# A change to a kernel

A Trainium2 kernel in raw Bass. Each change is traced through the code before it is run; then its result is given, and at the end why.

## The inputs

From the reference program:

~~~python
D_MODEL = 1024
BATCH = 1
SEQ = 512
DEPTH = 1
CTX_LEN = 256
GRID_W = 64
N_MIXERS = 2
EPS = 1e-6
N_MOD = 6
HG_EXPAND = 128
HG_HEADS = D_MODEL // HG_EXPAND
HG_DV = D_MODEL // HG_HEADS
HG_CHUNK = 64
N_HG_PROJ = 5
POOL_WINDOWS = (2, 4, 8, 16)
POOL_GROUPS = len(POOL_WINDOWS)
POOL_GDIM = D_MODEL // POOL_GROUPS
N_EXPERTS = 16
N_EXPERT_GROUPS = 4
EXPERTS_PER_GROUP = N_EXPERTS // N_EXPERT_GROUPS
TOP_K = 2
D_EXPERT = 256
DEPTH_2 = 2
CHUNK = 64
N_CONV_LAYERS = (DEPTH_2 + 1) // 2
N_GDN_LAYERS = DEPTH_2 // 2
CONV_WIDTH = 3
GDN_HEADS = 8
GDN_HEAD_DIM = D_MODEL // GDN_HEADS
GDN_QK_DIM = GDN_HEADS * GDN_HEAD_DIM
GDN_V_DIM = GDN_HEADS * GDN_HEAD_DIM
GDN_CONV_WIDTH = 4
GDN_IN_DIM = 2 * GDN_QK_DIM + 2 * GDN_V_DIM + 2 * GDN_HEADS
N_GROUPS = 8
EXPERTS_PER_GROUP_2 = 8
N_EXPERTS_2 = N_GROUPS * EXPERTS_PER_GROUP_2
D_EXPERT_2 = D_MODEL // 4
D_SHARED = D_MODEL // 2
MOE_BLOCK = 128
NORM_EPS = 1e-6
_drawn_inputs = setup_inputs
def setup_inputs(seed=0):
    out = dict(first_inputs(seed))
    for name, value in second_inputs(seed + 1).items():
        if name != "x":
            out[name + "_2"] = value
    return out
def setup_inputs(seed=0):
    import zlib
    import numpy as np
    out = dict(_drawn_inputs(seed))
    spreads = {}
    factors = {'ctx': 27.267,
     'c_ctx': 6.793,
     'hg_lb_bwd': 2.975,
     'gdn_norm_w_2': 14.11,
     'moe_group_b_2': 5.052,
     'moe_expert_b_2': 5.57,
     'hg_lb_fwd': 4.157}
    for name, (base, spread) in spreads.items():
        noise = np.random.default_rng([zlib.crc32(name.encode()), seed]).standard_normal(out[name].shape)
        drawn = base * np.exp(spread * noise) if base else spread * noise
        out[name] = __import__('jax').numpy.asarray(drawn.astype(out[name].dtype))
    for name, factor in factors.items():
        out[name] = (out[name] * factor).astype(out[name].dtype)
    return out
~~~

## The kernel

This version passes the check below. Parts that the changes do not touch are left out, as marked.

~~~python
F = 1024
NTOK = 512
NCTX = 256
EPS = 1e-6
class Dry:
    def __getattr__(self, name):
        return lambda *a, **k: self
    def __enter__(self):
        return self
    def __exit__(self, *a):
        return False
    def __gt__(self, other):
        return self
class Line:
    def __init__(self, name, sem, marks):
        self.name, self.sem, self.marks = name, sem, marks
    def begin(self, e):
        self.e, self.n, self.passed = e, 0, {}
    def mark(self, *label):
        self.n += 1
        if label:
            self.marks[label] = (self.sem, self.n)
        return self.sem, 1
    def here(self):
        return (self.sem, self.n)
    def end(self, name):
        self.marks["end", name, self.name] = self.here()
    def wait_ge(self, *marks):
        for m in marks:
            if m is not None and m[1] > self.passed.get(m[0], 0):
                self.e.wait_ge(m[0], m[1])
                self.passed[m[0]] = m[1]
# ... lines 33 to 39 left out
        self.sem, self.marks, self.n = sem, marks, 0
    def next(self, *label):
        self.n += 1
        if label:
            self.marks[label] = (self.sem, 16 * self.n)
        return self.sem, 16
# ... lines 46 to 52 left out
        self.which, self.held, self.n = list(which), held, 0
    def take(self, done):
        i = self.which[self.n % len(self.which)]
        self.n += 1
        before, self.held[i] = self.held.get(i), done
        return i, before
def program(nc, I, out):
# ... lines 60 to 65 left out
    i32 = mybir.dt.int32
# ... lines 67 to 73 left out
    def sem(name):
        return ctx.enter_context(nc.semaphore(name))
# ... lines 76 to 82 stand in the diff
                pass
    ring = sb("ring", [128, RINGN * 2048])
    ar = sb("arena", [128, 32256])
# ... lines 86 to 92 left out
    iota = sb("iota", [128, 128])
# ... lines 94 to 96 left out
    tile128 = sb("tile128", [128, 4])
# ... lines 98 to 107 left out
    def view(off, *shape):
        n = 1
        for s in shape:
            n *= s
        v = ar[:, off:off + n]
        if len(shape) == 1:
            return v
        names = "abcd"[:len(shape)]
        return v.rearrange(f"p ({' '.join(names)}) -> p {' '.join(names)}", **dict(zip(names, shape)))
    def part(off):
        return second[AR0 + off][:, :].rearrange("p (k n) -> p k n", k=8)
    def bc(a, *shape):
        return a.to_broadcast([a.shape[0], *shape])
    marks, bank_of, slot_of, pair_of = {}, {}, {}, {}
    state = {}
# ... lines 123 to 129 stand in the diff
    d_comb = [sem(f"d_comb{i}") for i in range(8)]
    d_over = [[sem(f"d_over{j}_{i}") for i in range(n)] for j, n in enumerate((7, 8, 8))]
    def at(*label):
        m = marks.get(label)
        if m is None and not state["dry"]:
            raise KeyError(label)
        return m
# ... lines 137 to 146 left out
    def banks(*which):
        return Turn(which, state["banks"])
    def slots(*which):
        return Turn(which, state["slots"])
    def meet(line, name):
        line.wait_ge(*(at("end", name, o) for o in ("pe", "ve", "ac", "gp") if o != line.name), line.here())
    def bank(*label):
        return PS[:, bank_of.get(label, 0), :]
    def take(turn, *label, done=None):
        bank_of[label], before = turn.take(done or ("ev", *label))
        if before:
            P.wait_ge(at(*before))
        return PS[:, bank_of[label], :]
    def mm(o, l, r, st, sp):
        return P.e.matmul(o, l, r, start=st, stop=sp)
# ... lines 162 to 167 left out
    def act(o, i, f, *label, **kw):
        A.wait_ge(A.here())
        A.e.activation(o, i, f, **kw).then_inc(*A.mark(*label))
    def tables():
        A.e.preload_act_table_set("natural_log_exp_and_others")
    def tt(o, a, b, op, *label):
        V.wait_ge(V.here())
        V.e.tensor_tensor(o, a, b, op).then_inc(*V.mark(*label))
    def ts(o, a, s1, s2, op0, op1, *label):
        V.wait_ge(V.here())
        if s2 is None:
            V.e.tensor_scalar(o, a, s1, None, op0).then_inc(*V.mark(*label))
        else:
            V.e.tensor_scalar(o, a, s1, s2, op0, op1).then_inc(*V.mark(*label))
    def stt(o, a, s, b, op0, op1, *label):
        V.wait_ge(V.here())
        V.e.scalar_tensor_tensor(o, a, s, b, op0, op1).then_inc(*V.mark(*label))
# ... lines 185 to 187 left out
    def cp(o, a, *label):
        V.wait_ge(V.here())
        V.e.tensor_copy(o, a).then_inc(*V.mark(*label))
    def recip(o, a, *label):
        V.wait_ge(V.here())
        V.e.reciprocal(o, a).then_inc(*V.mark(*label))
    def gtt(o, a, b, op, *label):
        G.wait_ge(G.here())
        G.e.tensor_tensor(o, a, b, op).then_inc(*G.mark(*label))
    def gcp(o, a, *label):
        G.wait_ge(G.here())
        G.e.tensor_copy(o, a).then_inc(*G.mark(*label))
    def fill(o, v, *label):
        G.wait_ge(G.here())
        G.e.memset(o, v).then_inc(*G.mark(*label))
    def sel(o, i, pattern, base, cm, *label, op=ALU.is_ge, fillv=0.0):
# ... lines 204 to 219 stand in the diff
        load(turn, src, 8, ("lo", *label), *label)
    def pair(*label):
        i = pair_of.get(label, 0)
        return [second[4 * 2048][:, (2 * i + j) * 2048:(2 * i + j + 1) * 2048].rearrange("p (k n) -> p k n", k=8) for j in range(2)]
    def high(done, *label):
        pair_of[label], before = state["pairs"]["turn"].take(done)
        A.wait_ge(at("ld", *label), at(*before) if before else None)
        act(pair(*label)[0], unit(*label), ACT.Copy, "hi", *label)
    def low(*label):
        hi, lo = pair(*label)
        V.wait_ge(at("ld", *label), at("hi", *label))
        tt(lo, unit(*label), hi.bitcast(f32), ALU.subtract, "lo", *label)
    def rsqrt(s, n, *label):
        act(s, s, ACT.Ln, scale=1.0 / n, bias=epsc[:, 0:1])
# ... lines 234 to 252 left out
    for name, src in (("gnorm", I["hg_gnorm"][0]), ("rb", I["router_b"]),
                      ("gb0", I["moe_group_b_2"][0]), ("eb0", I["moe_expert_b_2"][0]),
                      ("gb1", I["moe_group_b_2"][1]), ("eb1", I["moe_expert_b_2"][1]),
                      ("alog", I["gdn_a_log_2"][0]), ("dt", I["gdn_dt_bias_2"][0])):
# ... lines 257 to 270 left out
    xn_d = nc.dram_tensor("xn_d", (NTOK, F), f32, kind="Internal").ap()
# ... lines 272 to 306 left out
        G.e.iota(ioti, pattern=[[1, 128]], base=0, channel_multiplier=0).then_inc(*G.mark())
# ... lines 308 to 317 left out
    MODS = [(I["w_mod"][0], 0, 2, colA[:, BM:BM + 48], m1)]
# ... lines 319 to 323 left out
        which = MODS[n // 24][1]
# ... lines 325 to 342 left out
    def mod_ve(g):
        _, _, nv, bias, dest = MODS[g // 6]
# ... lines 345 to 355 left out
        for j, r, src in STAGED:
            S.e.dma_start(stage[r:r + src.shape[0], j, :], src).then_inc(*D("stage").next("ld", "stage"))
        turn = slots(*range(8))
        for n in range(8):
            mod_sp(n, turn)
        for o, src in ROWS:
            S.e.dma_start(o, src.partition_broadcast(128)).then_inc(*D("rows").next("ld", "rows"))
    def first_pe():
        turn = state["all"] = banks(0, 1, 2, 4, 5, 6, 7)
# ... lines 365 to 420 left out
    h2 = part(17408), part(23552)
# ... lines 422 to 426 left out
        turn = slots(0, 1)
        turn.n = 1
# ... lines 429 to 436 left out
        turn = state["all"]
# ... lines 438 to 488 left out
        act(lt, lt, ACT.Exp, scale=-1.0)
# ... lines 490 to 549 left out
        turn = slots(0, 4)
# ... lines 551 to 564 left out
        hi, lo = h2p[5]
# ... lines 566 to 581 left out
        hi, lo = h2p[7]
# ... lines 583 to 590 left out
        turn = state["body"]
# ... lines 592 to 631 left out
        for _ in proj_pe(0):
# ... lines 633 to 635 left out
        for _ in proj_pe(1):
# ... lines 637 to 663 left out
        label = ("hq", h) if key == "q" else ("h", it)
# ... lines 665 to 732 left out
        for _ in elem_ac(0):
# ... lines 734 to 761 left out
        label = ("hq", h) if key == "q" else ("h", it)
        V.wait_ge(at("ld", "h", key, h), at("hi", *label))
        hi, lo = h2p[slot]
# ... lines 765 to 821 left out
        before = None
# ... lines 823 to 848 left out
        for _ in elem_ve(0):
# ... lines 850 to 924 left out
        hi, lo = pair(name, u)
# ... lines 926 to 963 left out
        turn = slots(0, 1)
# ... lines 965 to 969 left out
        turn = slots(2, 3, 0)
# ... lines 971 to 982 left out
        turn = state["all"]
# ... lines 984 to 1060 left out
    def gate_gp():
# ... lines 1062 to 1064 left out
        G.wait_ge(G.here())
# ... lines 1066 to 1069 left out
        for i, a in enumerate(abm):
            G.e.dma_start(a.rearrange("p (s k) -> p s k", k=8), ab_d[i].rearrange("s (p k) -> p s k", p=128),
                          allow_slow_non_contiguous=True).then_inc(*D("abp").next("ld", "abp"))
    XN, H2T = view(4096, 4, F), view(8192, 8, 512)
    RT0 = 12288
    XG = [view(16384 + 1024 * i, F) for i in range(3)]
    XGT = [view(19456 + 1024 * i, 8, 128) for i in range(2)]
    SG = [view(21504 + 256 * i, 256) for i in range(2)]
# ... lines 1078 to 1083 stand in the diff
    RTY = view(31816, 64)
    FROW = view(27136, F)
    def square(src, c, *label):
        act(DIAG, src, ACT.Square, accum_out=rs[:, c:c + 1])
        rsqrt(rs[:, c:c + 1], F, *label)
    def norm_x(name, t):
        A.wait_ge(at("sq2", name, t))
        act(XN[:, t, :], x[:, t, :], ACT.Copy, "xn", name, t, scale=rs[:, 4 + t:5 + t])
    def norm_mixed_ve(name, t):
        V.wait_ge(at("sq2", name, t))
# ... lines 1094 to 1175 left out
    class Moe:
        def __init__(self, i, before, NE, ab_, weights, shared, gate_col, router):
# ... lines 1178 to 1189 left out
            tmp, NB, NOV = self.tmp, self.NB, self.NOV
# ... lines 1191 to 1199 left out
            if i == 0:
                self.L, self.t1, self.t2 = tmp(4, 16), tmp(16), tmp(16)
            else:
# ... lines 1203 to 1215 stand in the diff
            for s in shape:
                n *= s
            o = view(self.place, *shape)
            self.place += n
            assert self.place <= 14336
            return o
    MO = [Moe(0, "h", 16, abm[0], (I["moe_w_gate"][0], I["moe_w_up"][0], I["moe_w_down"][0]), None, m1[:, 40:48, 0], [I["router_w"]])]
# ... lines 1223 to 1226 left out
    def maybe(line, cond, body, *arrivals):
        n0, passed, a0 = line.n, dict(line.passed), [a.n for a in arrivals]
# ... lines 1229 to 1234 left out
        line.passed = passed
# ... lines 1236 to 1244 left out
    def router_sp(m):
        if m.i:
            S.wait_ge(at("ps", "L", m.i - 1))
        c = 0
        for src in m.router:
# ... lines 1250 to 1261 stand in the diff
                load(turn, m.weights[w][m.G_ * n + h].rearrange("(p k) n -> p k n", p=128), (8, 8, 2)[w], done_with(m, n, w), "m", m.i, n, w, h)
    def done_with(m, n, w):
        return ("ps", "down", m.i, n) if w == 2 else ("ps", "gu", m.i, n, w)
    def moe_load_more(m, turn, n, count):
        ring_ = [state["ring"][i] for i in range(8)]
        for w in range(3):
            for h in range(m.G_):
                j = m.G_ * (n - m.NS) + h
                wt, k = m.weights[w], (8, 8, 2)[w]
                def fetch():
                    src = None
                    if not state["dry"]:
                        e = S.e.value_load(m.eii[0:1, j:j + 1], min_val=0, max_val=m.NE - 1)
                        src = wt[bass.ds(e, 1)].rearrange("a (p k) n -> p (a k) n", p=128)
                    load(turn, src, k, done_with(m, n, w), "m", m.i, n, w, h)
                if h:
# ... lines 1278 to 1329 stand in the diff
        P.wait_ge(at("xg", m.i, n))
        for k in range(8):
            i = tr((ba, bb)[k // 4][:, (k % 4) * 128:(k % 4) * 128 + 128], XG[n % 3][:, k * 128:(k + 1) * 128])
        i.then_inc(*P.mark("ps", "turn", m.i, n))
    def gate_up_pe(m, n):
        turn = state["units"]
        b2 = take(turn, "gu", m.i, n, 0), take(turn, "gu", m.i, n, 1)
        P.wait_ge(at("ev", "ta", m.i, n), at("ev", "tb", m.i, n))
        for w, b in enumerate(b2):
            P.wait_ge(*(at("ld", "m", m.i, n, w, h) for h in range(m.G_)))
# ... lines 1340 to 1343 left out
            i.then_inc(*P.mark("ps", "gu", m.i, n, w))
    def hidden_pe(m, n):
        b = take(state["units"], "hid", m.i, n)
        P.wait_ge(at("ev", "gu", m.i, n, 1))
# ... lines 1348 to 1350 left out
    def down_pe(m, n):
        turn = state["units"]
        b2 = take(turn, "down", m.i, n, 0), take(turn, "down", m.i, n, 1)
        P.wait_ge(at("ev", "hid", m.i, n), *(at("ld", "m", m.i, n, 2, h) for h in range(m.G_)))
        us = [unit("m", m.i, n, 2, h, k=2) for h in range(m.G_)]
        for f, b in enumerate(b2):
            for k in range(2):
# ... lines 1358 to 1377 stand in the diff
                P.wait_ge(at("ld", "sd", m.i, 0), at("ld", "sd", m.i, 1), at("ev", "sh", m.i, 1, 1, 1))
                for k in range(4):
                    i = mm(b, SHA[:, k, t * 128:(t + 1) * 128], unit("sd", m.i, k // 2, k=2)[:, k % 2, n * 512:(n + 1) * 512], k == 0, k == 3)
                i.then_inc(*P.mark("ps", "sd", m.i, t, n))
# ... lines 1382 to 1389 left out
    def prep_ve(m, step):
# ... lines 1391 to 1393 left out
        else:
            b = bank("crow", m.i)
            V.wait_ge(at("ps", "crow", m.i))
            if m.i:
                rows_ = vec[:, m.place_b:m.place_b + 72]
# ... lines 1399 to 1403 left out
    def logits_pe(m, t):
        b = bank("L", m.i)
        P.wait_ge(at("ev", "h2T", m.i, t, 0), at("ev", "h2T", m.i, t, 1), at("wr", m.i))
# ... lines 1407 to 1409 left out
    def positions_pe(m):
# ... lines 1411 to 1415 left out
        mm(o[:, 1:5], onesb[:, :], M[:, 0:4], False, False)
        mm(o[:, 2:5], onesb[:, :], M[:, 0:3], False, False)
# ... lines 1418 to 1424 stand in the diff
        for n in range(8):
# ... lines 1426 to 1433 stand in the diff
            P.wait_ge(at("xn", m.before, t))
            for k in range(8):
                i = tr(b2[k // 4][:, (k % 4) * 128:(k % 4) * 128 + 128], XN[:, t, k * 128:(k + 1) * 128])
                if k % 4 == 3:
                    i.then_inc(*P.mark("ps", "h2T", m.i, t, k // 4))
            if t:
# ... lines 1440 to 1460 stand in the diff
                row_pe(DIAG, "frow", state["side"])
        count = count_of(m, P)
        hidden_pe(m, m.NS - 1)
# ... lines 1464 to 1474 stand in the diff
        V.wait_ge(at("ps", "turn", m.i, n), at("ps", "gu", m.i, n - 2, 1) if n > 1 else None)
        for k in range(4):
            ts(XGT[i][:, k, :], b[:, k * 128:(k + 1) * 128], m.ab[:, k:k + 1], m.ab[:, 8 + k:9 + k], ALU.mult, ALU.add, "ev", "ta", m.i, n)
    def gate_up_ve(m, n):
        V.wait_ge(at("ps", "gu", m.i, n, 1), at("ev", "gu", m.i, n, 0), at("ps", "hid", m.i, n - 2) if n > 1 else None)
        tt(AA[n % 2].rearrange("s (k p) -> s k p", k=2), SG[n % 2].rearrange("s (p k) -> s k p", k=2),
           bank("gu", m.i, n, 1)[:, 0:256].rearrange("s (p k) -> s k p", k=2), ALU.mult, "ev", "gu", m.i, n, 1)
    def hidden_ve(m, n):
# ... lines 1483 to 1503 stand in the diff
            yield
    BIG = 1024.0
    def first_max(a, n, g, oh, mx, cand, mn=None, label=()):
# ... lines 1507 to 1512 left out
    def one_hots(m, n):
        op3 = RTX[:, 0:4 * m.R].bitcast(bf16).rearrange("p (t k) -> p t k", k=m.R)
        oba = RTX[:, 512:512 + 8 * n].rearrange("p (t k) -> p t k", k=n)
        obp, obt = (RTX[:, o:o + 4 * n].bitcast(bf16).rearrange("p (t k) -> p t k", k=n) for o in (768, 896))
        return op3, oba, obp, obt
    f8 = lambda a: a.rearrange("p t n -> p (t n)")
# ... lines 1519 to 1522 left out
        hi = m.hh.bitcast(i32)
# ... lines 1524 to 1530 left out
    def unit_hots(m, n0, n1, *label):
        n = n1 - n0
        _, oba, obp, obt = one_hots(m, n)
        tt(oba, bc(iota[:, n0:n1].unsqueeze(1), 8, n), bc(f8(m.uu).unsqueeze(2), 8, n), ALU.is_equal)
        ts(obp, oba, tok1[:, 0:1], None, ALU.mult, None)
        wide = lambda a: a.rearrange("p (t m) k -> p t (m k)", m=2)
# ... lines 1537 to 1542 left out
    def index_ve(m, name, n0, n1, label):
        b = bank(name, m.i)[0:m.R, 0:n1 - n0]
# ... lines 1545 to 1550 stand in the diff
        V.wait_ge(at("ps", "L", m.i))
# ... lines 1552 to 1621 left out
    def more_places_ve(m, step):
        NE, NTH, NOV = m.NE, m.NTH, m.NOV
        if step == 0:
# ... lines 1625 to 1630 left out
            V.wait_ge(V.here())
# ... lines 1632 to 1636 left out
        elif step == 1:
            pp, ee, oo, bb, ff = m.pp, m.ee, m.oo, m.bb, m.ff
# ... lines 1639 to 1642 left out
            ts(ff, bb, 1.0, None, ALU.min, None)
            stt(oo, bb, float(NE - 1), oo, ALU.add, ALU.add)
# ... lines 1645 to 1663 stand in the diff
    def moe_ve(m):
        route_ve(m)
        gates_of_ve(m, 0)
        more_places_ve(m, 0)
# ... lines 1668 to 1707 stand in the diff
        V.wait_ge(at("ev", ("row", m.i), 1), at("ev", "frow", 1) if m.i == 0 else None)
        tiles_ve(mix, final if m.i == 0 else lambda t: post_ve(f"m{m.i}", t))
    def turn_ac(m, n):
        i, b = n % 2, bank("tb", m.i, n)
        A.wait_ge(at("ps", "turn", m.i, n), at("ps", "gu", m.i, n - 2, 1) if n > 1 else None)
        for k in range(4, 8):
            act(XGT[i][:, k, :], b[:, (k - 4) * 128:(k - 3) * 128], ACT.Identity, "ev", "tb", m.i, n, scale=m.ab[:, k:k + 1], bias=m.ab[:, 8 + k:9 + k])
    def gate_up_ac(m, n):
# ... lines 1716 to 1732 stand in the diff
        A.wait_ge(at("ps", "h2T", m.i, t, 1))
        act(H2T[:, 4:8, t * 128:(t + 1) * 128], bank("h2T", m.i, t, 1).rearrange("p (k s) -> p k s", s=128), ACT.Copy, "ev", "h2T", m.i, t, 1)
    def moe_ac(m):
        A.wait_ge(at("ld", "abp"))
# ... lines 1737 to 1747 left out
        more = shared_ac(m) if m.shared else iter(())
        turn_ac(m, 0)
        for n in range(m.NS):
            gate_up_ac(m, n)
            if n == m.NS - 1:
# ... lines 1753 to 1763 stand in the diff
            if n == 6 and m.i == 0:
# ... lines 1765 to 1774 left out
        if m.i == 0:
            A.wait_ge(at("w12", m.i))
            for t in range(4):
# ... lines 1778 to 1784 stand in the diff
            A.e.dma_start(out[0, t * 128:(t + 1) * 128, :], x[:, t, :]).then_inc(*D("out").next("out"))
        tiles_ac(name if m.i < 2 else None, first, (lambda t: again_ac(name, t)) if m.i < 2 else stored)
    def gather_gp(m, n):
        d = D(f"xg{n % 3}") if n < m.NS else state["over"][m.i][n - m.NS]
        G.wait_ge(at("idx" if n < m.NS else "idx2", m.i), at("xn_d", m.i), at("zx", m.i), at("ps", "turn", m.i, n - 3) if n > 2 else None)
# ... lines 1790 to 1793 left out
    def moe_gp(m):
        G.wait_ge(at(*m.after))
        fill(m.M[:, 4:5], 0.0, "mz", m.i)
        for o in XG:
# ... lines 1798 to 1810 stand in the diff
                out=m.ybuf[i], out_offset=None, in_=m.y_d, in_offset=bass.IndirectOffsetOnAxis(ap=m.yi[:, i // 2, i % 2:i % 2 + 1], axis=0),
                bounds_check=m.NY - 1, oob_is_err=False).then_inc(*state["comb"][i].next("comb", m.i, i))
# ... lines 1813 to 1829 left out
        turn = slots(0, 1, 2, 3)
# ... lines 1831 to 1835 left out
    def conv_pe():
        turn = state["all"]
        transposed2_pe(XN, "c0", turn, at("xn", "m0", 3))
        for n, (p, s) in enumerate(TODO):
            wp = pair("cv", n)
            P.wait_ge(at("hi", "cv", n), at("lo", "cv", n))
            b2 = take(turn, "cv", n, 0), take(turn, "cv", n, 1)
# ... lines 1843 to 1954 left out
    tok = lambda n: slice(64 * n, 64 * n + 64)
# ... lines 1956 to 1962 left out
        turn = state["all"]
# ... lines 1964 to 1974 left out
    def gates_pe():
        turn = state["all"]
# ... lines 1977 to 1985 left out
        for x_, (m, src) in enumerate(((mf, gg), (b64, gg), (ident, beta))):
            o = b[:, 32 * x_:32 * x_ + 32].rearrange("p (t c i) -> p t c i", c=2, i=4)
            for c in range(2):
                for g, hv in enumerate(HV):
                    i = mm(o[hv, :, c, :], m[:, 64 * c:64 * c + 64], src[:, :, 4 * g:4 * g + 4], True, True)
# ... lines 1991 to 1997 stand in the diff
        transposed2_ve(hG, "hG", abn[1][0], hGf)
# ... lines 1999 to 2040 left out
        act(g1, g1, ACT.Exp, scale=-1.0)
# ... lines 2042 to 2054 left out
        for _ in range(12):
# ... lines 2056 to 2058 left out
        for _ in range(8):
            next(N, None)
            next(U)
        for _ in N:
# ... lines 2063 to 2072 left out
        for _ in U:
# ... lines 2074 to 2123 left out
        turn, T = state["sol"], Ts[i % 2]
        bk2, bq = take(turn, "kk", i), take(turn, "qk", i)
        P.wait_ge(*(at("made", m, i) for m in range(4)))
        for b, s, label in ((bk2, 1, "kk"), (bq, 0, "qk")):
# ... lines 2128 to 2138 left out
        b, b2 = take(turn, "p2", i), take(turn, "p2t", i)
# ... lines 2140 to 2193 left out
        hi, lo = gparts[j % 2]
# ... lines 2195 to 2392 left out
        hi, lo = pair("go", u)
# ... lines 2394 to 2429 left out
        turn = state["all"] = banks(4, 5, 6, 7, 0, 1, 2, 3)
# ... lines 2431 to 2535 left out
    def gdn_sp():
# ... lines 2537 to 2544 left out
        turn = slots(3, 0)
        for u in range(1, 4):
            load2(turn, cols_of(w_out, 256 * u), "go", u)
        S.wait_ge(at("lo", "oT2", 1, 3))
        S.e.dma_start(x, x_d.rearrange("(t p) d -> p t d", p=128)).then_inc(*D("x2").next("ld", "x2"))
        state["slots"].update({s_: ("ps", "rc", 7, 1) for s_ in (1, 2)})
        state["slots"].update({s_: ("ps", "go", 3, 1) for s_ in (4, 5, 6, 7)})
    def sync(e):
# ... lines 2553 to 2557 left out
        gate_sp()
# ... lines 2559 to 2565 stand in the diff
        P.begin(e)
# ... lines 2567 to 2647 left out
~~~

## The check

Each version is built for the chip and then run in the instruction-level simulator with its race detector on. The run must end, and the outputs must be finite and agree with the reference within bounds. A version can fail by a data race, a semaphore race, a deadlock, NaN or inf, wrong values, a read of memory that it has not written, or a refusal by the build. The simulator fills memory that was never written with NaN and refuses most reads of bytes that still belong to an earlier tile.

## Change 1, to the kernel above

~~~diff
--- before.py
+++ after.py
@@ -76,7 +76,7 @@
     RINGN = 8
     second = {}
     AR0 = RINGN * 2048
-    for at_, n in ((2048, 2 * 2048), (6 * 2048 + 1024, 1024), (AR0 + 30976, 1024), (2 * 2048, 2 * 2048), (4 * 2048, 4 * 2048), *((AR0 + o, 4096) for o in (6144, 8192, 12288, 16384, 18432, 20480, 27136)),
+    for at_, n in ((2048, 2 * 2048), (6 * 2048 + 1024, 1024), (AR0 + 30976, 1024), (2 * 2048, 2 * 2048), (4 * 2048, 4 * 2048), (AR0 + 23040, 2048), (AR0 + 29184, 512), *((AR0 + o, 4096) for o in (6144, 8192, 12288, 16384, 18432, 20480, 27136)),
                    *((AR0 + o, 6144) for o in (0, 17408, 23552))):
         with nc.sbuf_tensor(f"before{at_}", [128, at_], f32):
             with nc.sbuf_tensor(f"second{at_}", [128, n], f32r) as second[at_]:
@@ -123,7 +123,7 @@
     P, V, A, G = (Line(n, sem(n + "_done"), marks) for n in ("pe", "ve", "ac", "gp"))
     S = Line("sp", None, marks)
     d_ring = [sem(f"d_ring{i}") for i in range(8)]
-    d_more = [sem(f"d_more{i}") for i in range(7)]
+    d_more = [sem(f"d_more{i}") for i in range(9)]
     names_of_loads = ("xc", "xl", "stage", "rows", "z0", "z1", "zq", "x", "wba", "x2", "router0", "router1", "router2",
                       "xn_d0", "xn_d1", "xn_d2", "y0", "y1", "xg0", "xg1", "xg2", "x_d", "out", "zero", "ab_d", "abp")
     d_sem = {n: sem("d_" + n) for n in names_of_loads}
@@ -204,16 +204,16 @@
         G.wait_ge(G.here())
         G.e.affine_select(out=o, in_=i, pattern=pattern, compare_op=op, fill=fillv,
                           base=base, channel_multiplier=cm).then_inc(*G.mark(*label))
-    EXTRA = {8: 14336, 9: 4096, 10: 6144, 11: 29768, 12: 23040, 13: 27136, 14: 25088}
-    def unit(*label, k=8):
+    EXTRA = {8: 14336, 9: 4096, 10: 6144, 11: 29768, 12: 23040, 13: 27136, 14: 25088, 15: 14336, 16: 15360}
+    def unit(*label, k=8, n=2048):
         s = slot_of.get(label, 0)
-        a = ring[:, s * 2048:(s + 1) * 2048] if s < RINGN else view(EXTRA[s], 2048)
+        a = ring[:, s * 2048:s * 2048 + n] if s < RINGN else view(EXTRA[s], n)
         return a.rearrange("p (k n) -> p k n", k=k)
-    def load(turn, src, k, done, *label):
+    def load(turn, src, k, done, *label, n=2048):
         slot_of[label], before = turn.take(done)
         if before:
             S.wait_ge(at(*before))
-        S.e.dma_start(unit(*label, k=k), src).then_inc(*state["ring"][slot_of[label]].next("ld", *label))
+        S.e.dma_start(unit(*label, k=k, n=n), src).then_inc(*state["ring"][slot_of[label]].next("ld", *label))
     def cols_of(w, c0):
         return w[:, c0:c0 + 256].rearrange("(k p) n -> p k n", p=128)
     def load2(turn, src, *label):
@@ -1078,6 +1078,8 @@
     AA = [view(22016 + 256 * i, 256) for i in range(2)]
     AT = [view(22528 + 256 * i, 2, 128) for i in range(2)]
     YB = [view(23040 + 1024 * i, F) for i in range(2)]
+    YP = [second[AR0 + 23040][:, 1024 * i:1024 * i + 1024] for i in range(2)]
+    WT = second[AR0 + 29184][:, :]
     GROW, DIAG = view(25088, F), view(26112, F)
     SHA = view(27136, 4, 512)
     RTX = view(29768, 2048)
@@ -1203,13 +1205,16 @@
                 self.gl, self.psel, self.sgate = tmp(4, 8), tmp(4), tmp(4)
             self.nov, self.ove, self.ovs, self.cn = (tmp(NE) for _ in range(4))
             self.pp, self.ee, self.oo, self.bb, self.ff, self.hh, self.rr, self.uu = (tmp(4, 2) for _ in range(8))
-            self.yi = tmp(4, 2).bitcast(i32)
+            if i == 0:
+                self.yi = tmp(4, 2).bitcast(i32)
+            else:
+                self.tokf, self.ws = tmp(NB, 4), tmp(NB)
             self.tz, self.idx = tmp(NB), tmp(NB).bitcast(i32)
             self.ei, self.eii, self.nvi = tmp(NOV), tmp(NOV).bitcast(i32), tmp(1).bitcast(i32)
             self.ybuf = [view(o + 1024 * j, F) for o, k in ((16384, 4), (14336, 2), (29768, 2)) for j in range(k)]
             self.bias = lbc[:, 0:self.NR]
             self.place_b = PLACE[f"gb{i - 1}"] if i else None
-            self.rate, self.row_at = (self.G_ + 1) // 2, 4 if i else 3
+            self.row_at = 10 if i else 3
             self.after = ("ps", {"h": "wo", "c": "co", "g": "go"}[before], 3, 1)
         def tmp(self, *shape):
             n = 1
@@ -1250,12 +1255,6 @@
             n = src.shape[1]
             S.e.dma_start(m.wr[:, :, c:c + n], src.rearrange("(p k) n -> p k n", p=128), allow_slow_non_contiguous=True).then_inc(*D(f"router{m.i}").next("router", m.i))
             c += n
-    def first_gates_sp(m, hs_):
-        free = {12: ("ps", "cv", 11, 1) if m.i == 1 else ("ps", "rc", 7, 1), 14: ("sq2", m.before, 3)}
-        free[13] = free[12]
-        for h in hs_:
-            state["slots"][12 + h] = free[12 + h]
-            load(slots(12 + h), m.weights[0][h].rearrange("(p k) n -> p k n", p=128), 8, done_with(m, 0, 0), "m", m.i, 0, 0, h)
     def moe_load(m, turn, n, ws, hs_=None):
         for w in ws:
             for h in hs_ or range(m.G_):
@@ -1278,52 +1277,63 @@
                     maybe(S, count > j, fetch, *ring_)
                 else:
                     fetch()
-    def shared_sp(m, n):
-        sgw, suw, sdw = m.shared
-        when = lambda k: n == k // m.rate
-        wide = lambda w, p: w[:, 256 * p:256 * p + 256].rearrange("(p k) n -> p k n", p=128)
-        down = lambda j: sdw[256 * j:256 * j + 256, :].rearrange("(k p) n -> p k n", p=128)
-        if n == -2:
-            state["slots"][8] = m.after
-            load(slots(8), wide(sgw, 0), 8, ("ps", "sh", m.i, 0, 1, 0), "sh", m.i, 0, 0)
-        if n == -1:
-            S.wait_ge(at("xn_d", m.i), at("ps", "h2T", m.i, 3, 1))
-            state["slots"][9] = state["slots"][10] = None
-            load(slots(9), wide(suw, 0), 8, ("ps", "sh", m.i, 0, 1, 1), "sh", m.i, 0, 1)
-            load(slots(10), wide(sgw, 1), 8, ("ps", "sh", m.i, 1, 1, 0), "sh", m.i, 1, 0)
-        if when(6):
-            load(slots(8), wide(suw, 1), 8, ("ps", "sh", m.i, 1, 1, 1), "sh", m.i, 1, 1)
-            state["slots"][11] = ("idx2", m.i)
-            load(slots(11), down(0), 2, ("ps", "sd", m.i, 3, 1), "sd", m.i, 0)
-        if when(8):
-            load(slots(9), down(1), 2, ("ps", "sd", m.i, 3, 1), "sd", m.i, 1)
+    def side_steps(n):
+        return 2 if n in (1, 3, 5, 12) else 1
+    def piece_sp(m, q):
+        p, w, h = q // 4, q // 2 % 2, q % 2
+        src = m.shared[w][:, 256 * p:256 * p + 256].rearrange("(p h k) n -> p h k n", h=2, k=4)[:, h]
+        load(slots(15 + h), src, 4, ("ps", "sh", m.i, p, w, h), "sh", m.i, p, w, h, n=1024)
+    def shared_down_sp(m, j):
+        load(slots((11, 8)[j]), m.shared[2][256 * j:256 * j + 256, :].rearrange("(k p) n -> p k n", p=128), 2, ("ps", "sd", m.i, 3, 1), "sd", m.i, j)
+    def expert_sp(m, turn, n, w, h):
+        load(turn, m.weights[w][m.G_ * n + h].rearrange("(p k) n -> p k n", p=128), 8, done_with(m, n, w), "m", m.i, n, w, h)
+    def begin_sp(m, turn):
+        free = ("ps", "cv", 11, 1) if m.i == 1 else ("ps", "rc", 7, 1)
+        state["slots"].update({12: free, 13: free, 14: ("sq2", m.before, 3), 15: m.after, 16: m.after, 9: None, 10: None})
+        expert_sp(m, slots(12), 0, 0, 0)
+        expert_sp(m, slots(13), 0, 0, 1)
+        for w, h in ((0, 2), (0, 3), (1, 0), (1, 1)):
+            expert_sp(m, turn, 0, w, h)
+        for q in range(2):
+            piece_sp(m, q)
+        for n, w, h in ((0, 1, 2), (0, 1, 3), (1, 0, 0), (1, 0, 1)):
+            expert_sp(m, turn, n, w, h)
+        S.wait_ge(at("xn_d", m.i), at("ps", "h2T", m.i, 3, 1))
+        expert_sp(m, slots(9), 1, 0, 2)
+        expert_sp(m, slots(10), 1, 0, 3)
+        expert_sp(m, slots(14), 1, 1, 0)
+        for q in range(2, 4):
+            piece_sp(m, q)
+        for h in range(1, 4):
+            expert_sp(m, turn, 1, 1, h)
     def moe_sp(m, turn):
         if m.shared:
-            first_gates_sp(m, (0, 1))
-            shared_sp(m, -2)
-            moe_load(m, turn, 0, (0,), (3,))
-            moe_load(m, turn, 0, (1,))
-            moe_load(m, turn, 1, (0,), (0, 1, 2))
-            first_gates_sp(m, (2,))
-            shared_sp(m, -1)
-            moe_load(m, turn, 1, (0,), (3,))
-            moe_load(m, turn, 1, (1,))
+            begin_sp(m, turn)
         else:
             moe_load(m, turn, 0, (0, 1))
             moe_load(m, turn, 1, (0, 1))
         for n in range(m.NS):
+            if m.shared and n in (2, 3, 4, 6):
+                piece_sp(m, {2: 4, 3: 5, 4: 6, 6: 7}[n])
+            if m.shared and n in (5, 9):
+                if n == 5:
+                    state["slots"][11] = ("tokf2", m.i)
+                else:
+                    state["slots"][8] = ("ps", "sh", m.i, 1, 1, 1)
+                shared_down_sp(m, n // 9)
             if n:
                 moe_load(m, turn, n - 1, (2,))
             if 0 < n < m.NS - 1:
                 moe_load(m, turn, n + 1, (0, 1))
-            if m.shared:
-                shared_sp(m, n)
             if n == 4 and m.i < 2:
                 router_sp(MO[m.i + 1])
         count = count_of(m, S)
         moe_load(m, turn, m.NS - 1, (2,))
         overflow(m, S, count, lambda n: moe_load_more(m, turn, n, count), *(state["ring"][i] for i in range(8)))
-        S.wait_ge(at("comb", m.i, 7))
+        if m.shared:
+            S.wait_ge(at("ps", "cm", m.i, m.NB - 1, 3, 1))
+        else:
+            S.wait_ge(at("comb", m.i, 7))
     def turn_pe(m, n):
         turn = state["units"]
         ba, bb = take(turn, "ta", m.i, n), take(turn, "tb", m.i, n)
@@ -1358,20 +1368,29 @@
                 for h in range(m.G_):
                     i = mm(b[m.hs2[h], :], AT[n % 2][:, k, m.hs2[h]], us[h][:, k, f * 512:(f + 1) * 512], k == 0, k == 1)
         i.then_inc(*P.mark("ps", "down", m.i, n))
+    def combine_pe(m, n):
+        P.wait_ge(at("W", m.i, n), at("ev", "down", m.i, n, 1))
+        for t in range(4):
+            for f in range(2):
+                b = take(state["units"], "cm", m.i, n, t, f)
+                for j in range(2):
+                    i = mm(b, WT[:, 128 * t:128 * t + 128], YP[j][:, 512 * f:512 * f + 512], j == 0, j == 1)
+                i.then_inc(*P.mark("ps", "cm", m.i, n, t, f))
     def shared_pe(m):
         turn = state["side"]
         for p in range(2):
-            for f in range(2):
-                for w in range(2):
-                    b, u = take(turn, "sh", m.i, p, f, w), unit("sh", m.i, p, w)
-                    P.wait_ge(at("ld", "sh", m.i, p, w))
-                    for k in range(8):
-                        P.wait_ge(at("h2", m.i, k))
-                        i = mm(b, u[:, k, f * 128:(f + 1) * 128], H2T[:, k, :], k == 0, k == 7)
-                        if k == 3:
-                            yield
-                    i.then_inc(*P.mark("ps", "sh", m.i, p, f, w))
-                    yield
+            for w in range(2):
+                b2 = [take(turn, "sh", m.i, p, w, f) for f in range(2)]
+                for h in range(2):
+                    u = unit("sh", m.i, p, w, h, k=4, n=1024)
+                    P.wait_ge(at("ld", "sh", m.i, p, w, h))
+                    for f, b in enumerate(b2):
+                        for k in range(4):
+                            P.wait_ge(at("h2", m.i, 4 * h + k))
+                            i = mm(b, u[:, k, f * 128:(f + 1) * 128], H2T[:, 4 * h + k, :], h + k == 0, h == 1 and k == 3)
+                        if f:
+                            i.then_inc(*P.mark("ps", "sh", m.i, p, w, h))
+                        yield
         for t in range(4):
             for n in range(2):
                 b = take(turn, "sd", m.i, t, n)
@@ -1418,7 +1437,7 @@
         mm(o[:, 3:5], onesb[:, :], M[:, 0:2], False, False)
         mm(o[:, 4:5], onesb[:, :], M[:, 0:1], False, True).then_inc(*P.mark("ps", "pos", m.i))
     def tokens_pe(m, name, n0, n1):
-        b = take(state["units"], name, m.i, done=({"tok": "idx", "tok2": "idx2"}[name], m.i))
+        b = take(state["units"], name, m.i, done=({"tok": "idx", "tok2": "idx2"}[name] if m.i == 0 else {"tok": "tokf", "tok2": "tokf2"}[name], m.i))
         o = b[0:m.R, 0:n1 - n0]
         op3, _, obp, obt = one_hots(m, n1 - n0)
         P.wait_ge(at("oh" + name, m.i))
@@ -1426,8 +1445,15 @@
             mm(o, op3[:, n, :], obp[:, n, :], n == 0, False)
             i = mm(o, op3[:, n, :], obt[:, n, :], False, n == 7)
         i.then_inc(*P.mark("ps", name, m.i))
+    def shares_pe(m, name, n):
+        b = take(state["units"], name, m.i)
+        op3, rows_ = share_hots(m, n)
+        P.wait_ge(at("oh" + name, m.i))
+        for j in range(8):
+            i = mm(b[0:m.R, 0:n], op3[:, j, :], rows_[:, j, :], j == 0, j == 7)
+        i.then_inc(*P.mark("ps", name, m.i))
     def moe_pe(m):
-        some, state["units"], state["side"] = banks(*range(7)), banks(*range(6)), banks(6, 7)
+        some, state["units"], state["side"] = banks(*range(7)), *((banks(*range(5), 7), banks(5, 6)) if m.shared else (banks(*range(6)), banks(6, 7)))
         take(banks(7), "L", m.i)
         for t in range(4):
             b2 = take(some, "h2T", m.i, t, 0), take(some, "h2T", m.i, t, 1)
@@ -1440,21 +1466,33 @@
                 logits_pe(m, t - 1)
         logits_pe(m, 3).then_inc(*P.mark("ps", "L", m.i))
         more = shared_pe(m) if m.shared else iter(())
+        next(more, None)
         positions_pe(m)
+        next(more, None)
         tokens_pe(m, "tok", 0, m.NS)
+        for _ in range(2):
+            next(more, None)
         turn_pe(m, 0)
         for n in range(m.NS):
             gate_up_pe(m, n)
+            if m.shared and n == 0:
+                shares_pe(m, "share", m.NS)
             if n:
                 hidden_pe(m, n - 1)
-            if n + 1 < m.NS:
+            if m.shared is None and n + 1 < m.NS:
                 turn_pe(m, n + 1)
             if n:
                 down_pe(m, n - 1)
-            for _ in range(m.rate):
+            if m.shared and n + 1 < m.NS:
+                turn_pe(m, n + 1)
+            if m.shared and n:
+                combine_pe(m, n - 1)
+            for _ in range(side_steps(n)):
                 next(more, None)
             if n == 1:
                 tokens_pe(m, "tok2", m.NS, m.NB)
+                if m.shared:
+                    shares_pe(m, "share2", m.NV)
             if n == m.row_at:
                 row_pe(DIAG, ("row", m.i), state["side"])
             if n == 6 and m.i == 0:
@@ -1464,11 +1502,15 @@
         for _ in more:
             pass
         down_pe(m, m.NS - 1)
+        if m.shared:
+            combine_pe(m, m.NS - 1)
         def one(n):
             turn_pe(m, n)
             gate_up_pe(m, n)
             hidden_pe(m, n)
             down_pe(m, n)
+            if m.shared:
+                combine_pe(m, n)
         overflow(m, P, count, one)
     def turn_ve(m, n):
         i, b = n % 2, bank("ta", m.i, n)
@@ -1483,21 +1525,40 @@
         V.wait_ge(at("ps", "hid", m.i, n), at("ps", "down", m.i, n - 2) if n > 1 else None)
         cp(AT[n % 2], bank("hid", m.i, n)[:, 0:256].rearrange("p (f s) -> p f s", s=128), "ev", "hid", m.i, n)
     def down_ve(m, n):
+        if m.shared:
+            for f in range(2):
+                V.wait_ge(at("ps", "down", m.i, n), at("hi", "y", m.i, n, f))
+                stt(YP[1][:, 512 * f:512 * f + 512], bank("down", m.i, n, f), m.ws[:, n:n + 1], YP[0][:, 512 * f:512 * f + 512].bitcast(f32),
+                    ALU.mult, ALU.subtract, "ev", "down", m.i, n, f)
+            return
         V.wait_ge(at("ps", "down", m.i, n), at("y", m.i, n - 2) if n > 1 else None)
         cp(YB[n % 2][:, 0:512], bank("down", m.i, n, 0), "ev", "down", m.i, n, 0)
-    SO = view(8192, 4, F)
+    def where_ve(m, n):
+        V.wait_ge(at("ps", "cm", m.i, n - 1, 3, 1) if n else None)
+        tt(WT.rearrange("p (t s) -> p t s", s=128), bc(iota[:, :].unsqueeze(1), 4, 128), bc(m.tokf[:, n, :].unsqueeze(2), 4, 128), ALU.is_equal, "W", m.i, n)
+    def combine_ve(m, n):
+        for t in range(4):
+            for f in range(2):
+                o, b = XN[:, t, 512 * f:512 * f + 512], bank("cm", m.i, n, t, f)
+                V.wait_ge(at("ps", "cm", m.i, n, t, f))
+                if n:
+                    tt(o, b, o, ALU.add, "ev", "cm", m.i, n, t, f)
+                else:
+                    cp(o, b, "ev", "cm", m.i, n, t, f)
     def shared_ve(m):
         for p in range(2):
-            for f in range(2):
-                yield from steps(3)
-                o = SHA[:, 2 * p + f, :]
-                V.wait_ge(at("ps", "sh", m.i, p, f, 1), at("ev", "sh", m.i, p, f, 0))
-                tt(o, o, bank("sh", m.i, p, f, 1), ALU.mult, "ev", "sh", m.i, p, f, 1)
+            for j in range(8):
+                if j == 7:
+                    for f in range(2):
+                        o = SHA[:, 2 * p + f, :]
+                        V.wait_ge(at("ps", "sh", m.i, p, 1, 1), at("ev", "sh", m.i, p, 0, f))
+                        tt(o, o, bank("sh", m.i, p, 1, f), ALU.mult, "ev", "sh", m.i, p, 1, f)
                 yield
         for t in range(4):
             for n in range(2):
+                o = XN[:, t, n * 512:(n + 1) * 512]
                 V.wait_ge(at("ps", "sd", m.i, t, n))
-                ts(SO[:, t, n * 512:(n + 1) * 512], bank("sd", m.i, t, n), m.sgate[:, t:t + 1], None, ALU.mult, None, "ev", "sd", m.i, t, n)
+                stt(o, bank("sd", m.i, t, n), m.sgate[:, t:t + 1], o, ALU.mult, ALU.add, "ev", "sd", m.i, t, n)
                 yield
     def steps(n):
         for _ in range(n):
@@ -1545,6 +1606,20 @@
         V.wait_ge(at("ps", name, m.i))
         ts(m.tz[0:m.R, n0:n1], b, 0.0, 5000.0, ALU.is_equal, ALU.mult)
         stt(m.idx[0:m.R, n0:n1], b, -1.0, m.tz[0:m.R, n0:n1], ALU.add, ALU.add, label, m.i)
+        if m.shared:
+            stt(m.tz[:, n0:n1], b, -1.0, m.tz[:, n0:n1], ALU.add, ALU.add, {"idx": "tokf", "idx2": "tokf2"}[label], m.i)
+    def columns_ve(m, n0, n1):
+        tt(m.tokf[:, n0:n1, :], bc(m.tz[:, n0:n1].unsqueeze(2), n1 - n0, 4), bc(tile128[:, :].unsqueeze(1), n1 - n0, 4), ALU.subtract)
+    def share_hots(m, n):
+        op3 = RTX[:, 1024:2048].rearrange("p (t k) -> p t k", k=128)
+        return op3, RTX[:, 640:640 + 8 * n].rearrange("p (t k) -> p t k", k=n)
+    def shares_ve(m, name, n):
+        op3, rows_ = share_hots(m, n)
+        tt(op3, bc(iota[:, :].unsqueeze(1), 8, 128), bc(f8(m.rr).unsqueeze(2), 8, 128), ALU.is_equal)
+        tt(rows_, one_hots(m, n)[1], bc(f8(m.w12).unsqueeze(2), 8, n), ALU.mult, "oh" + name, m.i)
+    def share_ve(m, name, n0, n1):
+        V.wait_ge(at("ps", name, m.i))
+        cp(m.ws[:, n0:n1], bank(name, m.i)[:, 0:n1 - n0], "ev", name, m.i)
     def route_ve(m):
         NE, eg = m.NE, m.eg
         b3 = bank("L", m.i)[:, 0:4 * m.NR].rearrange("p (t n) -> p t n", n=m.NR)
@@ -1645,19 +1720,26 @@
             tt(oo, oo, ee, ALU.subtract)
             tt(oo, oo, ff, ALU.mult)
             tt(ee, ee, oo, ALU.add)
-            stt(m.yi, ee, float(m.C), pp, ALU.mult, ALU.add, "yi", m.i)
+            if m.i == 0:
+                stt(m.yi, ee, float(m.C), pp, ALU.mult, ALU.add, "yi", m.i)
             unit_of(m)
             unit_hots(m, m.NS, m.NB)
             cp(m.rr, pp)
             row_hots(m, "ohtok2", m.i)
+            if m.shared:
+                shares_ve(m, "share2", m.NV)
         elif step == 2:
             big = RTX[:, 0:NOV * NE].rearrange("p (j e) -> p j e", e=NE)
             V.wait_ge(at("ps", "tok2", m.i))
+            if m.shared:
+                share_ve(m, "share2", m.NS, m.NB)
             tt(big, bc(m.ove.unsqueeze(1), NOV, NE), bc(iota[:, 0:NOV].unsqueeze(2), NOV, NE), ALU.is_le)
             red(m.ei, big, ALU.add)
             ts(m.eii, m.ei, float(NE - 1), None, ALU.min, None)
             cp(m.nvi, m.ove[:, NE - 1:NE], "ei", m.i)
             index_ve(m, "tok2", m.NS, m.NB, "idx2")
+            if m.shared:
+                columns_ve(m, m.NS, m.NB)
     def h2T_ve(m, t):
         V.wait_ge(at("ps", "h2T", m.i, t, 0))
         cp(H2T[:, 0:4, t * 128:(t + 1) * 128], bank("h2T", m.i, t, 0).rearrange("p (k s) -> p k s", s=128), "ev", "h2T", m.i, t, 0)
@@ -1668,40 +1750,56 @@
         more = shared_ve(m) if m.shared else iter(())
         turn_ve(m, 0)
         gates_of_ve(m, 1)
+        if m.shared:
+            shares_ve(m, "share", m.NS)
+            columns_ve(m, 0, m.NS)
+            where_ve(m, 0)
+            for _ in range(4):
+                next(more)
         for n in range(m.NS):
             gate_up_ve(m, n)
+            if m.shared and n == 0:
+                share_ve(m, "share", 0, m.NS)
             if n:
                 hidden_ve(m, n - 1)
-            if n + 1 < m.NS:
+            if m.shared is None and n + 1 < m.NS:
                 turn_ve(m, n + 1)
             if n:
                 down_ve(m, n - 1)
+            if m.shared and n + 1 < m.NS:
+                turn_ve(m, n + 1)
+            if m.shared and n:
+                combine_ve(m, n - 1)
+                where_ve(m, n)
             if n < 2:
                 more_places_ve(m, n + 1)
-            for _ in range(m.rate):
+            for _ in range(side_steps(n)):
                 next(more, None)
         count = count_of(m, V)
         hidden_ve(m, m.NS - 1)
         for _ in more:
             pass
         down_ve(m, m.NS - 1)
+        if m.shared:
+            combine_ve(m, m.NS - 1)
         def one(n):
+            if m.shared:
+                where_ve(m, n)
             turn_ve(m, n)
             gate_up_ve(m, n)
             hidden_ve(m, n)
             down_ve(m, n)
+            if m.shared:
+                combine_ve(m, n)
         overflow(m, V, count, one)
         def mix(t):
-            if m.shared is None:
-                V.wait_ge(at("a0", t))
-            else:
-                V.wait_ge(at("comb", m.i, 2 * t))
-                stt(XN[:, t, :], m.ybuf[2 * t], m.w12[:, t, 0:1], SO[:, t, :], ALU.mult, ALU.add)
+            if m.shared:
+                return
+            V.wait_ge(at("a0", t))
             V.wait_ge(at("comb", m.i, 2 * t + 1))
             stt(XN[:, t, :], m.ybuf[2 * t + 1], m.w12[:, t, 1:2], XN[:, t, :], ALU.mult, ALU.add, "mix", m.i, t)
-            if m.i == 0:
-                tt(XN[:, t, :], XN[:, t, :], GROW, ALU.mult)
-                tt(x[:, t, :], x[:, t, :], XN[:, t, :], ALU.add, "mix", m.i, t)
+            tt(XN[:, t, :], XN[:, t, :], GROW, ALU.mult)
+            tt(x[:, t, :], x[:, t, :], XN[:, t, :], ALU.add, "mix", m.i, t)
         def final(t):
             V.wait_ge(at("sq", "m0", t))
             stt(x[:, t, :], x[:, t, :], rs[:, t:t + 1], FROW, ALU.mult, ALU.mult, "x", "m0", t)
@@ -1716,17 +1814,23 @@
         A.wait_ge(at("ps", "gu", m.i, n, 0), at("ev", "gu", m.i, n - 2, 1) if n > 1 else None)
         act(SG[n % 2], bank("gu", m.i, n, 0)[:, 0:256], ACT.Silu, "ev", "gu", m.i, n, 0)
     def down_ac(m, n):
+        if m.shared:
+            for f in range(2):
+                A.wait_ge(at("ps", "down", m.i, n), at("ps", "cm", m.i, n - 1, 3, 1) if n else at("ev", "share", m.i), at("ev", "share2", m.i) if n >= m.NS else None)
+                act(YP[0][:, 512 * f:512 * f + 512], bank("down", m.i, n, f), ACT.Copy, "hi", "y", m.i, n, f, scale=m.ws[:, n:n + 1])
+            return
         A.wait_ge(at("ps", "down", m.i, n), at("y", m.i, n - 2) if n > 1 else None)
         act(YB[n % 2][:, 512:1024], bank("down", m.i, n, 1), ACT.Copy, "ev", "down", m.i, n, 1)
         A.wait_ge(at("ev", "down", m.i, n, 0), A.here())
         A.e.dma_start(m.y_d[128 * n:128 * n + 128, :], YB[n % 2]).then_inc(*D(f"y{n % 2}").next("y", m.i, n))
     def shared_ac(m):
         for p in range(2):
-            for f in range(2):
+            for j in range(8):
+                if j == 3:
+                    for f in range(2):
+                        A.wait_ge(at("ps", "sh", m.i, p, 0, 1), at("ps", "gu", m.i, 0, 0))
+                        act(SHA[:, 2 * p + f, :], bank("sh", m.i, p, 0, f), ACT.Silu, "ev", "sh", m.i, p, 0, f)
                 yield
-                A.wait_ge(at("ps", "sh", m.i, p, f, 0), at("ps", "gu", m.i, 0, 0))
-                act(SHA[:, 2 * p + f, :], bank("sh", m.i, p, f, 0), ACT.Silu, "ev", "sh", m.i, p, f, 0)
-                yield from steps(3)
     def h2T_ac(m, t):
         A.wait_ge(at("xn", m.before, t))
         A.e.dma_start(xn_d[128 * t:128 * t + 128, :], XN[:, t, :]).then_inc(*D(f"xn_d{m.i}").next("xn_d", m.i))
@@ -1753,11 +1857,13 @@
                 for _ in more:
                     pass
                 tables()
-            if n + 1 < m.NS:
+            if m.shared is None and n + 1 < m.NS:
                 turn_ac(m, n + 1)
             if n:
                 down_ac(m, n - 1)
-            for _ in range(m.rate):
+            if m.shared and n + 1 < m.NS:
+                turn_ac(m, n + 1)
+            for _ in range(4 * (n == 0) + side_steps(n)):
                 next(more, None)
             if n == m.row_at:
                 row_ac(GROW, ("row", m.i))
@@ -1778,7 +1884,7 @@
                 A.wait_ge(at("comb", m.i, 2 * t))
                 act(XN[:, t, :], m.ybuf[2 * t], ACT.Copy, "a0", t, scale=m.w12[:, t, 0:1])
         def first(t):
-            A.wait_ge(at("mix", m.i, t))
+            A.wait_ge(at("ev", "cm", m.i, m.NB - 1, t, 1) if m.shared else at("mix", m.i, t))
             square(x[:, t, :] if m.i == 0 else XN[:, t, :], t, "sq", name, t)
         def stored(t):
             A.wait_ge(at("x", name, t))
@@ -1798,13 +1904,15 @@
             fill(o, 0.0, "zx", m.i)
         for n in range(m.NS):
             gather_gp(m, n)
-            if n == 3:
-                G.wait_ge(at("sq2", m.before, 3), at("ps", "gu", m.i, 0, 0))
+            if n == (5 if m.shared else 3):
+                G.wait_ge(at("sq2", m.before, 3), at("ps", "gu", m.i, 1, 1) if m.shared else None)
                 row_gp(m.gate_col, DIAG, ("row", m.i))
             if n == 6 and m.i == 0:
                 row_gp(colD[:, 64:72], DIAG, "frow", at("ps", ("row", m.i), 1))
         count = count_of(m, G)
         overflow(m, G, count, lambda n: gather_gp(m, n))
+        if m.shared:
+            return
         G.wait_ge(at("yi", m.i), at("y", m.i, m.NB - 2), at("y", m.i, m.NB - 1))
         for i in range(8):
             G.e.indirect_dma_start(
@@ -1991,7 +2099,7 @@
         i.then_inc(*P.mark("ps", "gc"))
         yield
     def gates_first_ve():
-        V.wait_ge(at("comb", 1, 7), V.here())
+        V.wait_ge(at("ps", "cm", 1, MO[1].NB - 1, 3, 1), V.here())
         V.e.memset(WBA[:, :, 16:32], 0.0).then_inc(*V.mark("wba0"))
         V.end("gdn")
         meet(V, "gdn")
@@ -2559,7 +2667,7 @@
         state["slots"].update({s: ("ps", "wo", 3, 1) for s in (4, 5, 6, 7)})
         moe_sp(MO[0], slots(4, 5, 6, 7, 0, 1, 2, 3))
         conv_sp()
-        moe_sp(MO[1], slots(4, 5, 6, 7, 0, 1, 2, 3))
+        moe_sp(MO[1], slots(0, 1, 2, 3, 4, 5, 6, 7))
         gdn_sp()
         moe_sp(MO[2], slots(1, 2, 3, 0, 4, 5, 6, 7))
     def tensor(e):
~~~

### Trace

**1. Hunks in order.**
- Allocation: f32r aliases at arena 23040 (2048 words) and 29184 (512 words).
- `d_more` 7→9. `EXTRA` slots 15 and 16 halve slot 8's area. `unit`/`load` take `n`.
- `YP` aliases `YB`; `WT` is new.
- `Moe`: `yi` only for i=0; `tokf` and `ws` added; `rate` gone; `row_at` 10.
- SP: `begin_sp`, `piece_sp`, `shared_down_sp`; the end wait moves from "comb" to "cm".
- PE: `combine_pe`, new `shared_pe`, `shares_pe`; units on banks 0-4 and 7, side on 5 and 6.
- VE: `where_ve`, `combine_ve`, hi/lo `down_ve`, share columns.
- ACT: hi half, no y DMA. GP: later row, no y gather.
- `gates_first_ve` waits on "cm"; MoE 1 slot order starts at 0.

**2. Addresses.** `YP` is 23040..25088, the same words as slot 12. `SHA` is 27136..29184, so `WT` at 29184..29696 sits between it and `RTX` at 29768. Slots 15 and 16 are 14336..15360 and 15360..16384. Semaphores: indices 8..16 need nine, and nine exist. The `before{at_}` names remain distinct. SBUF does not grow, because these are aliases.

**3. Does slot 12 collide with `YP`?** It holds expert 0's first gate weight, read by `gate_up_pe(0)`. `down_ac(0)` waits for `("ps","down",i,0)`, a later PE mark. The Trainium skill's TensorE page says matmuls start and complete in program order, so this closes. Slot 13 lies under `SHA`; ACT's first write there waits for `("ps","gu",m.i,0,0)`.

**4. Slots 9 and 10 lie on `XN`, where results now accumulate.** They hold unit 1's w=0, h=2,3. Their load waits for "xn_d" and the last transpose. The first overwrite is `combine_ve(0)`, after `("ps","cm",i,0,0,0)`. PE issues that combine after `gate_up_pe(1)`, the reader. Slot 14 holds unit 1's w=1, h=0 on GROW/DIAG; `row_gp` now waits for `("ps","gu",m.i,1,1)`, the matching mark.

**5. PE side steps.** Each (p,w) yields four times: 16 steps, then 8 down steps. Four run before the loop. `side_steps` brings the total after n=0,1,2,3,4,5 to 5,7,8,10,11,13; after n=8 to 16; after n=15 to 24. VE starts with four and follows the same count. ACT reaches five at n=0.
- PE step 5 reuses banks 5 and 6, needing ACT's silu; that is ACT's fourth step at n=0, waiting for PE step 4.
- PE step 9 (n=3) needs VE's eighth (n=2).
- PE step 13 (n=5) needs ACT's twelfth (n=5), which waits only for PE step 12.

No cycle appears. `row_pe` at n=10 follows step 18, so no open accumulation owns the side banks.

**6. SP order.** Pieces 4,5,6,7 at n=2,3,4,6 wait for PE steps 6,8,10,12, reached at PE n=1,2,3,5. Each PE trip needs only loads from earlier SP trips or from the trip of the same number before the piece: at n=1, `down_pe(0)` uses weights from SP trip 1. The second shared down weight at n=9 waits for step 16 (PE n=8), whose `down_pe(7)` weights come from SP trip 8.

Ring start: slots 0..7 receive eight weights, then slots 0,1,2 wait for unit 0's gate/up marks. Unit 0 is fully issued by then. Trip 1 puts w2(0) in 3,4,5,6, the last waiting on `gu(1,0)`, which precedes `down_pe(0)`. A middle trip waits on gate n before loading w2(n-1); PE runs them in that order.

**7. Unit banks.** pos 0; tok 1; turn(0) 2,3; gu(0) 4,7; share 0; turn(1) 1,2; gu(1) 3,4; hid(0) 7; down(0) 0,1; turn(2) 2,3; cm(0) 4,7,0,1,2,3,4,7; tok2 0; share2 1. Bank 7 was taken by "L", and `take` waits for that eviction. VE and ACT both put `turn(n+1)` after `down(n-1)`, and VE puts it before combine, so banks 2 and 3 are released. Bank 0 returns at `down(1)` after "tokf2", from VE's trip n=1. The lines where positions and crow take banks are left out.

**8. Can ACT and VE read one down bank together?** ACT reads f, then VE waits for `("hi","y",...,f)`. While VE reads f=0, ACT is on the other bank. Each VE operation has one PSUM input. The next hi write waits for the previous "cm", which itself waited for VE's lo.

**9. Values.** hi = round(ws·down), lo = ws·down − hi; `WT` is an exact one-hot, so the two matmuls give the weighted sum. Empty slots: tz=5000, then 4999; minus 128t no match with 0..127, and their share is 0. Shared input row p·8+4h+k pairs with `H2T[:, 4h+k]`. `XN` is first written by `cp` at n=0, before any shared down addition at n=9. Each in-place VE operation waits for `V.here()`.

**10. `RTX` reuse.** For 16 units: `oba` 512..640, shares 640..768, `obp` from 768, `obt` from 896, share rows 1024..2048. Step 2 calls `share_ve` before writing `big`, and that waits for PE's read. Slot 11 waits for "tokf2", later still. `oba` must survive from `unit_hots` to `shares_ve`; the intervening bodies are partly left out.

**11. Removed waits.** The "comb" waits covered y reads. Now ACT's `first` waits for the final `("ev","cm",...,t,1)`, SP and the next stage for the final "cm". A skipped overflow path relies on `maybe`, left out. GP issues no y gather, so losing "yi" strands no printed read. `m.NV`, the tmp total (which `assert self.place <= 14336` checks at the build) and the "h2" writers, now needed before `positions_pe`, are not visible.

**12. Weighing.** No printed line gives a failure. The riskiest new access is accumulation into `XN` over live weight slots 9 and 10; `V.wait_ge(at("ps", "cm", m.i, n, t, f))`, after gate 1 in PE order, closes it. Remaining doubt lies in the unseen lines: early h2 ordering, scratch size and slot order for MoE 1. The forecast is a pass.

Verdict before the run: it passes the check (chance of passing: 72 in 100).

### Result

The version failed with a data race.

~~~text
RaceCondition: Single-core race (core 0)
WRITE(second28672) without proper synchronization with prior op READ(arena) which is Pool_sequencer instruction #224, but this WRITE is only synchronized with Pool_sequencer instructions through #223.
Prior Instruction I-29548 :  PL TensorLoad wait:S[ve_done]>=1038 out=[R[Pool_tmp_load_arena_29547]] in=[dt.int32@arena_set+14256:[[32256, 1], [1, 1]]] 
Current Instruction I-26609 : DVE TensorTensor wait:S[ve_done]>=1450 out=[dt.float32r@second28672_set+1536:[[4096, 128], [1, 512]]] in=[dt.float32@arena_set+26112:[[32256, 128], [1, 512]], dt.float32@second24576_set+1536:[[4096, 128], [1, 512]]] op=AluOpType.subtract  update:S[ve_done]++1
~~~

## Trying a fix

The prior operation is Pool's TensorLoad #224, which waits for `ve_done` 1038 and reads arena word 14256, in MoE scratch; it is likely the load of `m.nvi` in `count_of(m, G)`. The current DVE subtract writes 12288 + 1536 = 13824 to 14336, the low half of a later stage, likely gdn after MoE 1. Formerly Pool issued the "comb" gathers after that load, and `gates_first_ve` waited for `at("comb", 1, 7)`. The change returns from `moe_gp` first and waits for "cm", which orders VE after Pool's earlier gathers only. The count needs a later awaited arrival or mark of Pool. Reading it before gather `NS - 1` supplies one: `turn_pe` waits for that gather and the last combine follows. This needs no scratch write. MoE 2 gets the same order; SP already counts before its last ordinary load.

~~~diff
--- before.py
+++ after.py
@@ -1904,4 +1904,6 @@
             fill(o, 0.0, "zx", m.i)
         for n in range(m.NS):
+            if m.shared and n == m.NS - 1:
+                count = count_of(m, G)
             gather_gp(m, n)
             if n == (5 if m.shared else 3):
@@ -1910,5 +1912,6 @@
             if n == 6 and m.i == 0:
                 row_gp(colD[:, 64:72], DIAG, "frow", at("ps", ("row", m.i), 1))
-        count = count_of(m, G)
+        if not m.shared:
+            count = count_of(m, G)
         overflow(m, G, count, lambda n: gather_gp(m, n))
         if m.shared:
~~~

Pool issues gather `NS - 1` after the load; PE waits for its arrival, and VE waits for the final "cm". That orders the scratch write after the read. The count needs "ei", which VE marks in trip n=1, long before PE needs the last ordinary gather, so no cycle appears. The count register must survive one gather. The main doubt is a second race or wrong value hidden behind this one. Chance of passing: 77 in 100.

The patched version passed the check.

The run confirms that counting before gather `NS - 1` closes the race and that no second fault hid behind it; it was not run on a chip. It cures the fault, with one order more than needed: in MoE 2 no printed later stage reuses the scratch. The wait for "ei" costs that gather no freedom: it already waits for `("ps", "turn", m.i, NS - 4)`, and PE reaches that turn only after marks that VE makes after "ei". The only new order is that the gather follows Pool's load. That the load is of `m.nvi`, and the stage of the write, rest on left-out lines.

## Why change 1 failed

The rule, from the code and the message: a wait on another engine's counter covers only what is ordered before that mark. The load increments nothing, so something ordered after it must be awaited: a later mark of Pool, or the arrival of a DMA that Pool issues after it, directly or through another engine that waited for it. Before the change that arrival was "comb", awaited in `gates_first_ve` and in `mix`. `meet(V, "gdn")` can cover Pool's counter only through its last mark.

On a chip nothing would order the two either, so a late load could read overwritten scratch and choose a wrong branch. It is likely to run far earlier; harm is not run.

The trace in hindsight. Step 11 went wrong with "The "comb" waits covered y reads.", which took "comb" to cover nothing else. Its remark that losing "yi" strands no printed read holds for "yi", but it did not ask what ordered Pool's count load. It was assumed that a wait protects just the data its DMA moves; "comb" also proved that Pool had passed what it issued before its gathers.

The diff prints the clue: `count = count_of(m, G)` and `overflow(m, G, ...)` remain, then `return`, and the next stage's wait moves from a Pool-issued DMA to a PE mark. Scratch is bounded by `assert self.place <= 14336`, and the allocation list holds a 4096-word f32r alias at arena 12288, over that scratch. The loading form is shown in `S.e.value_load(m.eii...)`. The GDN write is not printed, but the reuse could be suspected.

Step 12 named `XN` as the riskiest access and so missed this one. Steps 3 and 4, on the slots under `YP` and `XN`, hold.

To carry over. When a change deletes an engine's last marked work and moves a later wait to another engine, list every unmarked read that engine still makes, register loads from scratch included, and find what orders those reads before the scratch is reused.
